# A change to a kernel

A Trainium2 kernel in Tile for eight cores. Each change is traced through the code before it is run; then its result is given, and at the end why.

## The inputs

From the reference program:

~~~python
D_MODEL = 1024
BATCH = 1
SEQ = 512
DEPTH = 1
CHUNK = 128
SGU_HEADS = 8
SGU_HEAD_DIM = D_MODEL // SGU_HEADS
SGU_WIDTH = SGU_HEADS * SGU_HEAD_DIM
POOL_WINDOWS = (2, 4, 8, 16)
POOL_GROUPS = len(POOL_WINDOWS)
POOL_WIDTH = D_MODEL
POOL_GROUP_DIM = POOL_WIDTH // POOL_GROUPS
N_BRANCHES = 2
SPLIT_SGU = 2 * SGU_WIDTH
SPLIT_POOL = SPLIT_SGU + POOL_WIDTH
IN_WIDTH = SPLIT_POOL + N_BRANCHES * D_MODEL
N_EXPERTS = 16
N_EXPERT_GROUPS = 4
EXPERTS_PER_GROUP = N_EXPERTS // N_EXPERT_GROUPS
TOP_K = 2
D_EXPERT = D_MODEL // 2
N_MOD = 6
EPS = 1e-6
kernel_name = 'hybrid_sgu_pool_grouped_moe_adaln'
_drawn_inputs = setup_float32
def setup_float32(seed: int = 0) -> dict:
    key = jax.random.key(0)
    ks = jax.random.split(key, 24)
    f32 = jnp.float32
    nrm = lambda k, shape, s: jax.random.normal(k, shape, f32) * s
    L, D = DEPTH, D_MODEL
    return {
        'x': nrm(ks[0], (BATCH, SEQ, D), 1.0),
        'c': nrm(ks[1], (BATCH, D), 1.0),
        'w_ada': nrm(ks[2], (L, D, N_MOD * D), 0.5 * D ** -0.5),
        'b_ada': nrm(ks[3], (L, N_MOD * D), 0.02),
        'norm_mix_g': 1.0 + nrm(ks[4], (L, D), 0.02),
        'w_in': nrm(ks[5], (L, D, IN_WIDTH), D ** -0.5),
        'v_norm_g': 1.0 + nrm(ks[6], (L, SGU_WIDTH), 0.02),
        'sgu_w': nrm(ks[7], (L, SGU_HEADS, CHUNK, CHUNK), CHUNK ** -0.5),
        'sgu_b': 1.0 + nrm(ks[8], (L, SGU_HEADS, CHUNK), 0.1),
        'pool_w': nrm(ks[9], (L, POOL_GROUPS, POOL_GROUP_DIM, POOL_GROUP_DIM), POOL_GROUP_DIM ** -0.5),
        'pool_scale': 1.0 + nrm(ks[10], (L, POOL_WIDTH), 0.1),
        'w_branch_a': nrm(ks[11], (L, SGU_WIDTH, D), SGU_WIDTH ** -0.5),
        'w_branch_b': nrm(ks[12], (L, POOL_WIDTH, D), POOL_WIDTH ** -0.5),
        'w_out': nrm(ks[13], (L, D, D), D ** -0.5),
        'norm_ffn_g': 1.0 + nrm(ks[14], (L, D), 0.02),
        'router_w': nrm(ks[15], (D, N_EXPERTS), D ** -0.5),
        'router_bias': nrm(ks[16], (N_EXPERTS,), 0.01),
        'w_exp_gate': nrm(ks[17], (L, N_EXPERTS, D, D_EXPERT), D ** -0.5),
        'w_exp_up': nrm(ks[18], (L, N_EXPERTS, D, D_EXPERT), D ** -0.5),
        'w_exp_down': nrm(ks[19], (L, N_EXPERTS, D_EXPERT, D), D_EXPERT ** -0.5),
        'final_norm_g': 1.0 + nrm(ks[20], (D,), 0.02),
    }
def setup_float32(seed=0):
    import zlib
    import numpy as np
    out = dict(_drawn_inputs(seed))
    spreads = {}
    factors = {'norm_mix_g': 6.159,
     'v_norm_g': 17.753,
     'final_norm_g': 8.116,
     'norm_ffn_g': 8.0,
     'router_bias': 4.248}
    for name, (base, spread) in spreads.items():
        noise = np.random.default_rng([zlib.crc32(name.encode()), seed]).standard_normal(out[name].shape)
        drawn = base * np.exp(spread * noise) if base else spread * noise
        out[name] = jnp.asarray(drawn.astype(out[name].dtype))
    for name, factor in factors.items():
        out[name] = (out[name] * factor).astype(out[name].dtype)
    return out
def setup_inputs():
    return {k: jnp.asarray(v).astype(jnp.bfloat16) for k, v in setup_float32(0).items()}
~~~

## The kernel

This version passes the check below. Parts that the changes do not touch are left out, as marked.

~~~python
import numpy as np
import ml_dtypes
from contextlib import ExitStack
import concourse.bass as bass
from concourse import mybir
AF = mybir.ActivationFunctionType
OP = mybir.AluOpType
AX = mybir.AxisListType
BF = mybir.dt.bfloat16
F32 = mybir.dt.float32
F16 = mybir.dt.float16
GROUP = [list(range(8))]
EPS = 1e-6
SYNC = mybir.DependencyInfo(mybir.DependencyClass.Sync, mybir.DependencyReason.DATA)
ALL = ("core_a", "core_b", "hbm")
QUAD = ("core_a", "core_b")
GROUPS = ("core_b", "hbm")
C = 160
NS = 4 * C
HS = (C - 64, 64)
OFF = (0, C - 64)
TS = (4 * HS[0] // 128, 4 * HS[1] // 128)
NT = sum(TS)
PART_SCALE = float(ml_dtypes.bfloat16((C - 0.3) / HS[0]))
assert PART_SCALE * HS[0] <= C < PART_SCALE * (HS[0] + 1)
CX = 512 - C
NX = 4 * CX
TX = NX // 128
I32 = mybir.dt.int32
def input_shard_spec():
    return {
        "c": (None, ALL),
        "w_ada": (None, ALL, None),
        "norm_ffn_g": (None, ALL),
        "v_norm_g": (None, ALL),
        "sgu_w": (None, ALL, None, None),
        "sgu_b": (None, ALL, None),
        "pool_w": (None, QUAD, None, "hbm"),
        "pool_scale": (None, ALL),
        "w_branch_a": (None, None, ALL),
        "w_branch_b": (None, None, ALL),
        "w_out": (None, None, ALL),
        "router_w": (ALL, None),
        "w_exp_gate": (None, GROUPS, None, "core_a"),
        "w_exp_up": (None, GROUPS, None, "core_a"),
        "w_exp_down": (None, GROUPS, "core_a", None),
        "final_norm_g": (ALL,),
    }
def _const_tables():
    bf = ml_dtypes.bfloat16
    i = np.arange(128)
    ident = np.eye(128, dtype=np.float32)
    causal_t = (i[:, None] <= i[None, :]).astype(np.float32)
    before = (i[:, None] < i[None, :]).astype(np.float32)
    ones = np.ones((128, 128), np.float32)
    mats = np.concatenate([ident, causal_t, before, ones], axis=1).astype(bf)
    band = np.zeros((4, 128, 4, 128), np.float32)
    for g, w in enumerate((2, 4, 8, 16)):
        d = i[None, :] - i[:, None]
        inside = ((d >= 0) & (d < w)).astype(np.float32)
        first = inside / np.minimum(i + 1, w)[None, :].astype(np.float32) - ident
        hi = first.astype(bf).astype(np.float32)
        band[g, :, 0] = hi
        band[g, :, 1] = first - hi
        band[g, :, 2] = inside / w - ident
        dp = d + 128
        band[g, :, 3] = ((dp >= 0) & (dp < w)).astype(np.float32) / w
    band = band.reshape(4 * 128, 512).astype(bf)
    slot_id = (512 * np.arange(4)[:, None] + np.arange(C)[None, :] + 1).reshape(-1)
    back = np.concatenate([slot_id.reshape(4, C)[:, o : o + n].reshape(-1) for o, n in zip(OFF, HS)])
    iota = np.broadcast_to(slot_id, (128, NS)).astype(np.float16)
    base = np.broadcast_to(np.tile(512 * np.arange(4) + 1, 4) / 128.0, (128, 16)).astype(np.float16)
    tie = np.where(np.arange(4)[:, None] <= np.arange(4)[None, :], -1e-30, 0.0).reshape(-1)
    small = tie.astype(np.float32)
    small = np.concatenate([np.broadcast_to(small, (128, small.size)), back.reshape(NT, 128).T], axis=1)
    parts = (mats, iota, base, small.astype(np.float32))
    bits = [np.ascontiguousarray(a).view(np.uint16) for a in parts]
    beyond = (512 * np.arange(4)[:, None] + C + np.arange(CX)[None, :] + 1).reshape(-1)
    iota_x = np.ascontiguousarray(np.broadcast_to(beyond, (128, NX)).astype(np.float16)).view(bf)
    pi_x = np.ascontiguousarray(beyond.reshape(TX, 128).T).astype(np.float32)
    return np.ascontiguousarray(np.concatenate(bits, axis=1)).view(bf), band, iota_x, pi_x
def kernel(tc, ins, outs):
    nc = tc.nc
    V, S, T, G = nc.vector, nc.scalar, nc.tensor, nc.gpsimd
    out = outs[0]
    tab_np, band_np, iota_np, pi_np = _const_tables()
    tab_d = nc.inline_tensor(tab_np, name="tab_c")
    band_d = nc.inline_tensor(band_np, name="band_c")
    iota_d = nc.inline_tensor(iota_np, name="iota_c")
    pi_d = nc.inline_tensor(pi_np, name="pi_c")
    es = ExitStack()
    sb = es.enter_context(tc.sbuf_pool(name="sb", bufs=1))
    wk = es.enter_context(tc.sbuf_pool(name="wk", bufs=2))
    dr = es.enter_context(tc.tile_pool(name="dr", bufs=1, space=bass.MemoryType.DRAM))
    pm = es.enter_context(tc.psum_pool(name="pm", bufs=8))
    def bank(shape=(128, 512), name="mm", dtype=F32):
        return pm.tile(list(shape), dtype, name=name, tag="mm")
    def after(dma, *insts):
        for i in insts:
            tc.add_manual_dep(dma.ins, i.ins.name, SYNC, reason="load order")
        return dma
    S.preload_act_table(AF.Gelu_apprx_tanh)
    cT = sb.tile([128, 1], BF, name="cT")
    nc.sync.dma_start(cT[:], ins["c"][0, :].rearrange("(p o) -> p o", o=1))
    wada = sb.tile([128, 6144], BF, name="wada", tag="wada")
    for m in range(2):
        nc.sync.dma_start(wada[:, m * 1024 : (m + 1) * 1024], ins["w_ada"][0, :, m * 1024 : (m + 1) * 1024])
    TW = 512 + NS + 16 + 32 + 2 * NT
    tab = sb.tile([128, TW], BF, name="tab")
    nc.sync.dma_start(tab[:, 0:128], tab_d[:, 0:128])
    ident, causal_t, before, ones = (tab[:, k * 128 : (k + 1) * 128] for k in range(4))
    iota = tab[:, 512 : 512 + NS].bitcast(F16)
    c_base = tab[:, 512 + NS : 528 + NS].bitcast(F16)
    small = tab[:, 528 + NS : TW].bitcast(F32)
    c_tie, c_pi = small[:, 0:16], small[:, 16 : 16 + NT]
    x = sb.tile([128, 4, 1024], BF, name="x", tag="big0")
    def load_x(ch):
        return nc.sync.dma_start(x[:, ch, :], ins["x"][0, ch * 128 : (ch + 1) * 128, :])
    load_x(0)
    load_x(1)
    bmix = sb.tile([128, 2, 8], BF, name="bmix")
    nc.sync.dma_start(bmix[:], ins["b_ada"][0, 0:2048].rearrange("(m p j) -> p m j", m=2, j=8))
    gmix = sb.tile([128, 8], BF, name="gmix")
    nc.sync.dma_start(gmix[:], ins["norm_mix_g"][0, :].rearrange("(p j) -> p j", j=8))
    load_x(2)
    pid = nc.sync.partition_id()
    grp = pid // 2
    tpid = T.partition_id()
    tgrp = tpid // 2
    texp = tpid % 4
    win_v = ins["w_in"][0, :, :].rearrange("(p j) e -> p j e", j=8)
    def win_tile(name, n):
        return sb.tile([128, 8, n], BF, name=name, tag=name)
    w_v, w_p, w_u, w_ga, w_gb = (
        win_tile(nm, n) for nm, n in (("w_v", 128), ("w_p", 128), ("w_u", 128), ("w_ga", 128), ("w_gb", 128))
    )
    hh8 = sb.tile([128, 8, 512], BF, name="hh8", tag="hh8")
    hl8 = sb.tile([128, 8, 512], F16, name="hl8", tag="hl8")
    hh = [hh8[:, j, :] for j in range(8)]
    hl = [hl8[:, j, :] for j in range(8)]
    band = sb.tile([128, 4, 128], BF, name="band")
    wpool = sb.tile([128, 2, 128], BF, name="wpool")
    rows2 = sb.tile([2, 128], BF, name="rows2")
    rows5 = sb.tile([5, 128], BF, name="rows5")
    sguw = sb.tile([128, 128], BF, name="sguw")
    sgub = sb.tile([128, 128], BF, name="sgub")
    wb, wa, wo = (sb.tile([128, 8, 128], BF, name=nm) for nm in ("wb", "wa", "wo"))
    rw = sb.tile([128, 16], BF, name="rw")
    rbias = sb.tile([128, 16], BF, name="rbias")
    fgrow = sb.tile([128, 128], BF, name="fgrow")
    paced = []
    def load(dst, src, *deps, q=nc.sync):
        paced.append(after(q.dma_start(dst, src), *deps, *paced[-3:-2]))
    def load_win(t, col, *deps):
        load(t[:], win_v[:, :, bass.ds(col, t.shape[2])], *deps)
    def load_kp(t, name, *deps):
        load(t[:], ins[name][0, :, :].rearrange("(p j) e -> p j e", j=8), *deps)
    wgu, wd = {}, {}
    def load_gate_up(e, *deps, tag=None, first=True, rest=True):
        if tag:
            t = sb.tile([128, 2, 8, 256], BF, name=f"wgu{e}", tag=tag)
        elif first:
            t = r_p[:].rearrange("p h r f -> p (h r f)")[:, e * 4096 : (e + 1) * 4096]
            t = t.rearrange("p (i j f) -> p i j f", i=2, j=8)
        else:
            t = wgu[e]
        wgu[e] = t
        gate, up = (ins[nm][0, e, :, :].rearrange("(p j) f -> p j f", j=8) for nm in ("w_exp_gate", "w_exp_up"))
        if first and rest:
            load(t[:, 0], gate, *deps)
        elif first:
            load(t[:, 0, 0:3], gate[:, 0:3], *deps)
        else:
            load(t[:, 0, 3:8], gate[:, 3:8], *deps)
        if rest:
            load(t[:, 1], up, *deps)
    def load_down(es_, tag, q=nc.sync):
        t = sb.tile([128, len(es_), 2, 1024], BF, name=f"wd{es_[0]}", tag=tag)
        for n, e in enumerate(es_):
            load(t[:, n], ins["w_exp_down"][0, e, :, :].rearrange("(a p) d -> p a d", p=128), q=q)
            wd[e] = t[:, n]
    def loads_1(dep):
        for half in range(2):
            j = slice(4 * half, 4 * half + 4)
            load(w_v[:, j, :], win_v[:, j, bass.ds(pid * 128 + 1024, 128)], *([] if half else [dep]))
        load_win(w_p, pid * 128 + 2048)
        load_win(w_u, pid * 128)
        load_win(w_ga, pid * 128 + 3072)
        load(band[:], band_d[bass.ds(grp * 128, 128), :].rearrange("p (k q) -> p k q", k=4))
        nc.sync.dma_start(wpool[:], ins["pool_w"][0, 0, :, :].rearrange("(j p) e -> p j e", p=128))
        load(wada[:, 2048:4096], ins["w_ada"][0, :, 2048:4096])
        load(wada[:, 4096:6144], ins["w_ada"][0, :, 4096:6144])
        load(tab[:, 128:], tab_d[:, 128:])
    def loads_rms():
        nc.sync.dma_start(rms_d[:, :], rstdx[:])
        load_win(w_gb, pid * 128 + 4096)
        nc.sync.dma_start(sguw[:], ins["sgu_w"][0, 0, :, :])
        nc.sync.dma_start(rows2[0:1, :], ins["v_norm_g"][:, :])
        nc.sync.dma_start(rows2[1:2, :], ins["pool_scale"][:, :])
        nc.sync.dma_start(rrow[:], rms_d[:, :].rearrange("p c -> (p c)").partition_broadcast(128))
        nc.sync.dma_start(rows5[0:1, :], ins["norm_ffn_g"][:, :])
        nc.sync.dma_start(
            rows5[1:5, :], ins["b_ada"][0, 2048:6144].rearrange("(m q) -> m q", m=4)[:, bass.ds(pid * 128, 128)]
        )
        nc.sync.dma_start(sgub[:], ins["sgu_b"][0, 0, :].partition_broadcast(128))
    def loads_2(dep):
        load_kp(wa, "w_branch_a", dep)
        load_kp(wb, "w_branch_b")
        nc.sync.dma_start(rw[:], ins["router_w"][:, :])
        nc.sync.dma_start(rbias[:], ins["router_bias"][:].partition_broadcast(128))
    def loads_3(dep):
        load_kp(wo, "w_out", dep)
        nc.sync.dma_start(fgrow[:], ins["final_norm_g"][:].partition_broadcast(128))
    r_mod = sb.tile([128, 8, 16], F32, name="r_mod")
    r_m2 = sb.tile([128, 8, 4], F32, name="r_m2")
    r_st = sb.tile([128, 8, 24], F32, name="r_st")
    r_ya = sb.tile([128, 2, 8, 512], BF, name="r_ya")
    r_yb = [sb.tile([128, 8, 512], BF, name=f"r_yb{i}") for i in range(2)]
    r_p = sb.tile([128, 2, 8, 512], BF, name="r_p")
    r_mg = [sb.tile([128, 8, 256], BF, name=f"r_mg{i}") for i in range(3)]
    r_mg3 = sb.tile([128, 2, 8, 128], BF, name="r_mg3")
    r_sl = sb.tile([128, 8, 16], F32, name="r_sl")
    r_rt = [sb.tile([128, 8, 17 * n], F32, name=f"r_rt{i}") for i, n in enumerate((2, 1, 1))]
    r_x = [sb.tile([128, 8, n], BF, name=f"r_x{i}") for i, n in enumerate(HS)]
    r_y = [sb.tile([128, 8, n], BF, name=f"r_y{i}") for i, n in enumerate(HS)]
    r_o = [sb.tile([128, 8, 128], BF, name=f"r_o{i}") for i in range(4)]
    r_ss = [sb.tile([128, 8, n], F32, name=f"r_ss{i}") for i, n in enumerate((1, 1, 2))]
    def pieces(t):
        return 2 if len(t.shape) == 4 else 1
    class Exchange:
        def __init__(self, cc, tiles):
            self.cc, self.sem = cc, {}
            sems = list(cc.sems)
            for t in tiles:
                self.sem[id(t)] = [sems.pop() for _ in range(pieces(t))]
        def run(self, dst, src, **pattern):
            sem = self.sem[id(dst)].pop()
            if len(dst.shape) == 4:
                dst = dst[:, 1 - len(self.sem[id(dst)])]
            flat = dst[:].rearrange("p r f -> p (r f)") if "sizes" in pattern else dst[:]
            inc = self.cc.remote_dma_broadcast_einops(flat, src, remote_sem=sem, **pattern)
            self.cc.wait_inc(sem, inc, acquire=[dst[:]])
        def gather(self, dst, src):
            self.run(dst, src, repeat="R p f -> S p R f")
        def gather_pj(self, dst, src):
            self.run(dst, src, repeat="R (q j) f -> S (R q) (j f)", sizes={"j": 8})
        def alltoall(self, dst, src):
            self.run(dst, src, rearrange="R p (S d) -> S p R d")
        def alltoall_pj(self, dst, src):
            self.run(dst, src, rearrange="R (q j) (S f) -> S (R q) (j f)", sizes={"j": 8, "S": 8})
    arrive = [r_mod, r_m2, r_st, r_ya, *r_yb, r_p, *r_mg, r_mg3, r_sl, *r_rt, *r_x]
    E = mybir.EngineType
    es.enter_context(tc.manual_schedule(engines={E.PE, E.Activation, E.DVE, E.Pool, E.SP}))
    main = tc.collective(replica_groups=GROUP, shared_outs=[t[:] for t in arrive], sems=sum(map(pieces, arrive)))
    ex = Exchange(main.__enter__(), arrive)
    mhalf = sb.tile([128, 4], F32, name="mhalf")
    G.memset(mhalf[:], -0.5)
    part_scale = sb.tile([128, 128], BF, name="part_scale")
    G.memset(part_scale[:], PART_SCALE)
    cwz = sb.tile([128, 4, 128], BF, name="cwz")
    G.memset(cwz[:], 0.0)
    ones32 = sb.tile([128, 128], F32, name="ones32")
    G.memset(ones32[:], 1.0)
    eps1 = sb.tile([128, 1], F32, name="eps1")
    G.memset(eps1[:], EPS)
    def rsqrt(dst, src, n):
        G.tensor_tensor(dst, src, mhalf[:, 0:n], OP.pow)
    def rsqrt_mean(dst, ssq, l):
        S.activation(l, ssq, AF.Ln, scale=1.0 / 1024, bias=eps1[:])
        S.activation(dst, l, AF.Exp, scale=-0.5)
    def lo16(ap):
        return ap.bitcast(F16)
    wz = sb.tile([128, 640], BF, name="wz")
    V.memset(wz[:], 0.0)
    cth = sb.tile([128, 1], F32, name="cth")
    S.activation(cth[:], cT[:], AF.Tanh, scale=0.5)
    cact = sb.tile([128, 1], F32, name="cact")
    V.scalar_tensor_tensor(cact[:], cth[:], 1.0, cT[:], OP.add, OP.mult)
    cact2 = sb.tile([128, 2], F16, name="cact2")
    V.tensor_scalar(cact2[:, 0:1], cact[:], 0.5, None, OP.mult)
    V.scalar_tensor_tensor(cact2[:, 1:2], cact[:], 0.5, cact2[:, 0:1], OP.mult, OP.subtract)
    def warm(n, *deps):
        ps = bank(name="warm") if n else None
        for i in range(n):
            mm = T.matmul(ps[:], wz[:, 0:128], wz[:, 128:640], start=True, stop=True)
            if i == 0:
                after(mm, *deps)
    ssx = sb.tile([128, 4], F32, name="ssx")
    junk = sb.tile([128, 1024], BF, name="junk", tag="f2")
    junk2 = sb.tile([128, 1024], BF, name="junk2", tag="ug")
    for ch in (0, 2):
        S.activation(junk[:], x[:, ch, :], AF.Square, accum_out=ssx[:, ch : ch + 1])
    warm(6)
    ps_md = bank((128, 16, 32), "ps_md")
    cact32 = cact2[:].unsqueeze(1).to_broadcast([128, 16, 2])
    for m in range(2):
        w = wada[:, m * 1024 : (m + 1) * 1024].rearrange("p (q j) -> p j q", j=8)
        for j in range(8):
            mm = T.matmul(ps_md[:, m * 8 + j, :], w[:, j, :], cact32, start=True, stop=True)
        if m == 0:
            after(load_x(3), mm)
            warm(1)
    mods = sb.tile([128, 16], F32, name="mods")
    got_mods = V.tensor_reduce(mods[:], ps_md[:, :, 0:2], axis=AX.X, op=OP.add)
    ex.gather(r_mod, mods[:])
    loads_1(got_mods)
    V.scalar_tensor_tensor(junk2[:], x[:, 1, :], 1.0, x[:, 1, :], OP.mult, OP.mult, accum_out=ssx[:, 1:2])
    xps = [bank((128, 2, 512), f"xps{i}", BF) for i in range(4)]
    for ch in range(4):
        warm((2, 0, 0, 0)[ch])
        for j in (0, 4, 1, 5, 2, 6, 3, 7):
            T.transpose(
                xps[j % 4][:, j // 4, ch * 128 : (ch + 1) * 128],
                x[:, ch, :].rearrange("t (p j) -> t j p", j=8)[:, j, :], ident,
            )
    mod1 = sb.tile([128, 16], F32, name="mod1")
    V.tensor_reduce(mod1[:], r_mod[:].rearrange("p r f -> p f r"), axis=AX.X, op=OP.add)
    V.tensor_tensor(mod1[:], mod1[:], bmix[:].rearrange("p m j -> p (m j)"), OP.add)
    amix = sb.tile([128, 8], F32, name="amix")
    V.scalar_tensor_tensor(amix[:], mod1[:, 8:16], 1.0, gmix[:], OP.add, OP.mult)
    sh2 = sb.tile([128, 8, 2], F16, name="sh2")
    msx = sb.tile([128, 4], F32, name="msx")
    rstdx = sb.tile([128, 4], F32, name="rstdx")
    ps_v = bank(name="ps_v")
    vb = sb.tile([128, 128], F32, name="vb")
    ps_sc = bank((128, 4, 2), "ps_sc")
    def shift_col(n, w):
        for k in range(8):
            T.matmul(ps_sc[:, n, :], w[:, k, :], sh2[:, k, :], start=(k == 0), stop=(k == 7))
    vcol = sb.tile([128, 1], F32, name="vcol")
    vdiag = sb.tile([128, 128], F32, name="vdiag")
    ps_vb = bank((128, 128), "ps_vb")
    rms_d = dr.tile([128, 4], F32, name="rms_d")
    def v_shift():
        shift_col(0, w_v)
        V.tensor_reduce(vcol[:], ps_sc[:, 0, :], axis=AX.X, op=OP.add)
        V.tensor_scalar(vdiag[:], ident, vcol[:], None, OP.mult)
    hk = {k: sb.tile([128, 512], F32, name=f"hk{k}", tag=t) for k, t in ((2, "f0"), (6, "f1"))}
    def hi_in(k):
        ps, a = xps[k % 4][:, k // 4, :], amix[:, k : k + 1]
        if k in hk:
            S.activation(hk[k][:], ps, AF.Copy, scale=a)
            G.tensor_copy(hh[k], hk[k][:])
            G.tensor_tensor(hl[k], hk[k][:], hh[k], OP.subtract)
        elif k == 1:
            V.tensor_scalar(hh[k], ps, a, None, OP.mult)
        else:
            S.activation(hh[k], ps, AF.Copy, scale=a)
    def lo_in(k):
        V.scalar_tensor_tensor(hl[k], xps[k % 4][:, k // 4, :], amix[:, k : k + 1], hh[k], OP.mult, OP.subtract)
# ... lines 351 to 359 left out
    def v_in(ns):
        for n in ns:
            i, k = "hl".index(vseq[n][0]), int(vseq[n][1])
            for ch in range(4):
                c = slice(ch * 128, (ch + 1) * 128)
                T.matmul(
                    ps_v[:, c], (hh, hl)[i][k][:, c], w_v[:, k, :],
                    start=(n == 0 and ch == 0), stop=(n == 15), skip_group_check=True,
                )
# ... lines 369 to 385 left out
    rrow = sb.tile([128, 512], F32, name="rrow", tag="rrow")
    loads_rms()
    shift_col(1, w_u)
    vpre = sb.tile([128, 4, 128], F32, name="vpre", tag="f0")
    vg = sb.tile([128, 4, 128], F32, name="vg", tag="vg")
    st = sb.tile([128, 24], F32, name="st")
# ... lines 392 to 400 left out
    pTh = sb.tile([128, 4, 128], BF, name="pTh")
    pTl = sb.tile([128, 4, 128], F16, name="pTl")
    def pool_in(ch):
        ps = bank((128, 128))
        for k in range(8):
            for i, h in enumerate((hh, hl)):
                T.matmul(
                    ps[:], h[k][:, ch * 128 : (ch + 1) * 128], w_p[:, k, :],
                    start=(k == 0 and i == 0), stop=(k == 7 and i == 1),
                )
        S.activation(pTh[:, ch, :], ps[:], AF.Copy, scale=rstdx[:, ch : ch + 1])
        V.scalar_tensor_tensor(pTl[:, ch, :], ps[:], rstdx[:, ch : ch + 1], pTh[:, ch, :], OP.mult, OP.subtract)
    def pool_window(hf):
# ... lines 414 to 423 left out
        pq = sb.tile([128, 512], BF, name=f"pq{hf}")
# ... lines 425 to 432 left out
    scol = sb.tile([128, 3], F32, name="scol")
    V.tensor_reduce(scol[:, 0:1], ps_sc[:, 1, :], axis=AX.X, op=OP.add)
    mv = sb.tile([128, 4, 2], F32, name="mv")
    for ch in range(4):
        V.bn_aggr(mv[:, ch, :], r_st[:, :, ch * 6 : ch * 6 + 6])
    vv = sb.tile([128, 4], F32, name="vv")
    V.tensor_scalar(vv[:], mv[:, :, 1], EPS, None, OP.add)
    rstdv = sb.tile([128, 4], F32, name="rstdv")
    rsqrt(rstdv[:], vv[:], 4)
    def chan_major(w, ps=None, ks=range(8)):
        ps = ps or bank()
        for k in ks:
            for i, h in enumerate((hh, hl)):
                T.matmul(ps[:], w[:, k, :], h[k], start=(k == 0 and i == 0), stop=(k == 7 and i == 1))
        return ps
# ... lines 448 to 451 left out
    pw, prow2, prow5 = ps_t[:, 0:128], ps_t[:, 128:130], ps_t[:, 130:135]
    T.transpose(pw, sguw[:], ident)
    T.transpose(prow2, rows2[:], ident[0:2, 0:2])
    T.transpose(prow5, rows5[:], ident[0:5, 0:5])
    for ch in range(4):
        T.transpose(ps_t[:, 136 + ch * 128 : 264 + ch * 128], x[:, ch, bass.ds(tpid * 128, 128)], ident)
    ps_m2 = bank((128, 8, 4, 2), "ps_m2")
    for s in range(8):
# ... lines 460 to 463 left out
    def mix(hf):
# ... lines 465 to 472 left out
        yb = sb.tile([128, 512], BF, name=f"yb{hf}")
# ... lines 474 to 477 left out
    wsT = sb.tile([128, 128], BF, name="wsT")
    def times_rms(dst, ps):
        V.tensor_tensor(
            dst[:].rearrange("q (c p) -> q c p", c=4), ps[:].rearrange("q (c p) -> q c p", c=4),
            rrow[:].rearrange("q (p c) -> q c p", c=4), OP.mult,
        )
    vn = sb.tile([128, 4, 128], F32, name="vn", tag="f0")
    vnh = sb.tile([128, 4, 128], BF, name="vnh")
    vnl = sb.tile([128, 4, 128], F16, name="vnl")
# ... lines 487 to 490 left out
    upre = sb.tile([128, 512], F32, name="upre", tag="f1")
    times_rms(upre, ps_u)
    ug = sb.tile([128, 512], F32, name="ug", tag="ug")
    S.activation(ug[:], upre[:], AF.Gelu_apprx_tanh, bias=scol[:, 0:1])
    cols2 = sb.tile([128, 2], F32, name="cols2")
    V.tensor_copy(cols2[:], prow2)
    vng, psc = cols2[:, 0:1], cols2[:, 1:2]
    V.tensor_tensor(wsT[:], pw, causal_t, OP.mult)
    cols5 = sb.tile([128, 5], F32, name="cols5")
    V.tensor_copy(cols5[:], prow5)
    mods2 = sb.tile([128, 32], F32, name="mods2")
    V.tensor_reduce(mods2[:], ps_m2[:].rearrange("p s m i -> p (s m) i"), axis=AX.X, op=OP.add)
    ex.alltoall(r_m2, mods2[:])
    mix(0)
    xT = sb.tile([128, 512], BF, name="xT")
    S.activation(xT[:], ps_t[:, 136:648], AF.Copy)
    ps_s = bank()
    for ch in range(4):
        o = ps_s[:, ch * 128 : (ch + 1) * 128]
        T.matmul(o, vnh[:, ch, :], wsT[:], start=True, stop=False)
        T.matmul(o, vnl[:, ch, :], wsT[:], start=False, stop=True)
    sg = sb.tile([128, 512], F32, name="sg", tag="f2")
    V.scalar_tensor_tensor(
        sg[:].rearrange("p (a b) -> p a b", a=4), ps_s[:].rearrange("p (a b) -> p a b", a=4), vng,
        sgub[:].unsqueeze(1).to_broadcast([128, 4, 128]), OP.mult, OP.add,
    )
    ya = sb.tile([128, 2, 512], BF, name="ya", tag="ya")
    for hf in range(2):
        c = slice(hf * 256, (hf + 1) * 256)
        V.tensor_tensor(sg[:, c], sg[:, c], ug[:, c], OP.mult)
        S.activation(ya[:, hf, 0:256], sg[:, c], AF.Copy)
    for hf in range(2):
        c = slice(hf * 256, (hf + 1) * 256)
        got_ya = V.tensor_tensor(lo16(ya[:, hf, 256:512]), sg[:, c], ya[:, hf, 0:256], OP.subtract)
        ex.gather_pj(r_ya, ya[:, hf])
    chan_major(w_ga, ps_ga, range(2))
    gffn, bown = cols5[:, 0:1], cols5[:, 1:5]
    chan_major(w_ga, ps_ga, range(2, 4))
    mix(1)
    shift_col(2, w_ga)
    shift_col(3, w_gb)
    V.tensor_reduce(scol[:, 1:3], ps_sc[:, 2:4, :], axis=AX.X, op=OP.add)
    got_sc = V.tensor_scalar(scol[:, 1:3], scol[:, 1:3], 0.5, None, OP.mult)
    ident32 = sb.tile([128, 128], F32, name="ident32")
    G.tensor_copy(ident32[:], ident)
    rw32 = sb.tile([128, 16], F32, name="rw32")
    V.tensor_copy(rw32[:], rw[:])
    b4 = rbias[:].rearrange("p (g e) -> p g e", g=4)
    pairb = sb.tile([128, 4, 6], F32, name="pairb")
    def pair_sums(dst, src, shape):
        V.tensor_tensor(dst[:, :, 0:2], src[:, :, 0::2], src[:, :, 1::2], OP.add)
        V.tensor_tensor(
            dst[:, :, 2:6].rearrange("p g (a b) -> p g a b", a=2),
            src[:, :, 0:2].unsqueeze(3).to_broadcast([128, shape, 2, 2]),
            src[:, :, 2:4].unsqueeze(2).to_broadcast([128, shape, 2, 2]), OP.add,
        )
    pair_sums(pairb[:], b4, 4)
    mod = sb.tile([128, 4], F32, name="mod")
    V.tensor_reduce(mod[:], r_m2[:].rearrange("p r f -> p f r"), axis=AX.X, op=OP.add)
    V.tensor_tensor(mod[:], mod[:], bown, OP.add)
    shf, gf = mod[:, 1:2], mod[:, 3:4]
    gmh = sb.tile([128, 1], F32, name="gmh")
    V.tensor_scalar(gmh[:], mod[:, 0:1], 0.5, None, OP.mult)
    gp = sb.tile([128, 1], F32, name="gp")
    V.scalar_tensor_tensor(gp[:], mod[:, 2:3], 1.0, gffn, OP.add, OP.mult)
    rwg = sb.tile([128, 16], F32, name="rwg")
    V.tensor_scalar(rwg[:], rw[:], gp[:], None, OP.mult)
    shb = sb.tile([128, 128], F32, name="shb")
    V.tensor_scalar(shb[:], ones, shf, None, OP.mult)
    gfd = sb.tile([128, 128], BF, name="gfd")
    G.tensor_scalar(gfd[:], ident, gf, None, OP.mult)
    def gate(n, ps):
        pre = sb.tile([128, 512], F32, name=f"gpre{n}", tag=f"f{n}")
        times_rms(pre, ps)
        t = sb.tile([128, 512], F32, name=f"gate{n}")
        S.activation(t[:], pre[:], AF.Tanh, scale=0.5, bias=scol[:, n + 1 : n + 2])
        return t
    chan_major(w_ga, ps_ga, range(4, 8))
    ta = gate(0, ps_ga)
    ps_gb = chan_major(w_gb)
    tb = gate(1, ps_gb)
    S.preload_act_table_set("natural_log_exp_and_others")
    m2 = sb.tile([128, 512], F32, name="m2", tag="f2")
    def branch_a(qt):
        c = slice(qt * 128, (qt + 1) * 128)
        ps_a = bank((128, 128))
        for k in range(8):
            for i in range(2):
                r = r_ya[:, qt // 2, k, i * 256 + (qt % 2) * 128 : i * 256 + (qt % 2) * 128 + 128]
                T.matmul(ps_a[:], wa[:, k, :], lo16(r) if i else r, start=(k == 0 and i == 0), stop=(k == 7 and i == 1))
        V.scalar_tensor_tensor(m2[:, c], ta[:, c], 1.0, ps_a[:], OP.add, OP.mult)
    def branch_b(t0, n):
        c = slice(t0, t0 + n)
        ps_b = bank((128, n))
        for k in range(8):
            for i in range(2):
                r = r_yb[t0 // 256][:, k, i * 256 + t0 % 256 : i * 256 + t0 % 256 + n]
                T.matmul(ps_b[:], wb[:, k, :], lo16(r) if i else r, start=(k == 0 and i == 0), stop=(k == 7 and i == 1))
        m1 = sb.tile([128, n], F32, name=f"m1_{t0}")
        V.scalar_tensor_tensor(m1[:], tb[:, c], 1.0, ps_b[:], OP.add, OP.mult)
        V.tensor_tensor(m1[:], m1[:], m2[:, c], OP.add)
        mg = sb.tile([128, 2 * n], BF, name=f"mg{t0}")
        S.activation(mg[:, 0:n], m1[:], AF.Copy)
        got_mg = V.tensor_tensor(lo16(mg[:, n : 2 * n]), m1[:], mg[:, 0:n], OP.subtract)
        ex.gather_pj(r_mg[t0 // 128] if n == 128 else r_mg3, mg[:])
        return got_mg
    for qt in range(4):
        branch_a(qt)
        if qt < 3:
            got_mg = branch_b(qt * 128, 128)
        if qt == 0:
            loads_3(got_mg)
    for t0 in (384, 448):
        got_mg = branch_b(t0, 64)
    ps_sl = bank((128, 16), "ps_sl")
    T.matmul(ps_sl[:], shb[:], rw32[:], start=True, stop=True)
    slp = sb.tile([128, 16], F32, name="slp")
    V.tensor_copy(slp[:], ps_sl[:])
    ex.gather(r_sl, slp[:])
    load_gate_up(0, got_mg)
    shl = sb.tile([128, 16], F32, name="shl")
    x1 = sb.tile([128, 512], F32, name="x1", tag="vg")
    rt = sb.tile([128, 4, 17], F32, name="rt")
    xsq = sb.tile([128, 4, 128], F32, name="xsq", tag="rrow")
    ps_lg = [bank((128, n, 17), f"ps_lg{i}") for i, n in enumerate((2, 1, 1))]
    parts = (slice(0, 2), slice(2, 3), slice(3, 4))
    def out_proj(t0, n):
        c = slice(t0, t0 + n)
        ps_o = bank((128, n))
        for k in range(8):
            for i in range(2):
                r = (r_mg[t0 // 128] if n == 128 else r_mg3[:, t0 % 128 // 64])[:, k, i * n : (i + 1) * n]
                T.matmul(ps_o[:], wo[:, k, :], lo16(r) if i else r, start=(k == 0 and i == 0), stop=(k == 7 and i == 1))
        V.scalar_tensor_tensor(x1[:, c], ps_o[:], gmh[:], xT[:, c], OP.mult, OP.add)
        S.activation(xsq[:].rearrange("p a b -> p (a b)")[:, c], x1[:, c], AF.Square)
    def partials(qt):
        xq = x1[:, qt * 128 : (qt + 1) * 128]
        lq = ps_lg[max(qt - 1, 0)][:, qt if qt < 2 else 0, :]
        T.matmul(lq[:, 0:16], xq, rwg[:], start=(qt != 1), stop=True, skip_group_check=True)
        return T.matmul(lq[:, 16:17], xsq[:, qt, :], ones32[:, 0:1], start=False, stop=True, skip_group_check=True)
    def send_partials(h):
        c = parts[h]
        got = V.tensor_copy(rt[:, c, :], ps_lg[h][:])
        ex.gather(r_rt[h], rt[:, c, :].rearrange("p c e -> p (c e)"))
        return got
    out_proj(0, 128)
    out_proj(128, 128)
    partials(0)
    out_proj(256, 128)
    out_proj(384, 64)
    partials(1)
    send_partials(0)
    out_proj(448, 64)
    partials(2)
    send_partials(1)
    got_rt = partials(3)
    send_partials(2)
    ps_x2 = [bank((128, 128), f"ps_x2{i}") for i in range(4)]
    for qt in range(4):
        T.matmul(ps_x2[qt][:], x1[:, qt * 128 : (qt + 1) * 128], ident32[:], start=True, stop=True)
    V.tensor_reduce(shl[:], r_sl[:].rearrange("p r f -> p f r"), axis=AX.X, op=OP.add)
    load_gate_up(1, got_rt)
    load_gate_up(2, tag="hh8")
    load_gate_up(3, tag="hl8", rest=False)
    R = sb.tile([128, 4, 17], F32, name="R")
    def t4(name, n=4, dt=F32):
        return sb.tile([128, 4, n], dt, name=name)
    rstd2, ln2, mxn, sm = (sb.tile([128, 4], F32, name=n) for n in ("rstd2", "ln2", "mxn", "sm_"))
    lg, ez, sel = t4("lg", 16), t4("ez", 16), t4("sel", 16)
    pair = sb.tile([128, 16, 6], F32, name="pair")
    pairs = sb.tile([128, 4, 24], F32, name="pairs")
    score = t4("score")
    E4 = sb.tile([128, 4, 4, 4], F32, name="E4")
    Mb = sb.tile([128, 16], BF, name="Mb")
    last = {}
    def r_squares(n):
        v = r_rt[n][:].rearrange("p r (c e) -> p c e r", e=17)
        V.tensor_reduce(R[:, parts[n], 16:17], v[:, :, 16:17, :], axis=AX.X, op=OP.add)
    def r_rms(c, h):
        rsqrt_mean(rstd2[:, c], R[:, c, 16], ln2[:, c])
    def r_logits(n):
        v = r_rt[n][:].rearrange("p r (c e) -> p c e r", e=17)
        last["R"] = V.tensor_reduce(R[:, parts[n], 0:16], v[:, :, 0:16, :], axis=AX.X, op=OP.add)
    def r_scale(c, h):
        for ch in (2 * h, 2 * h + 1):
            V.scalar_tensor_tensor(lg[:, ch], R[:, ch, 0:16], rstd2[:, ch : ch + 1], shl[:], OP.mult, OP.add)
    def r_max(c, h):
        V.tensor_reduce(mxn[:, c], lg[:, c], axis=AX.X, op=OP.max, negate=True)
        for ch in (2 * h, 2 * h + 1):
            S.activation(ez[:, ch], lg[:, ch], AF.Exp, bias=mxn[:, ch : ch + 1])
    def r_pair1(c, h):
        e4 = ez[:, c].rearrange("p c (g e) -> p (c g) e", g=4)
        pr = pair[:, 8 * h : 8 * h + 8]
        V.tensor_tensor(pr[:, :, 0:2], e4[:, :, 0::2], e4[:, :, 1::2], OP.add)
        V.tensor_reduce(sm[:, c], ez[:, c], axis=AX.X, op=OP.add)
    def r_pair2(c, h):
        e4 = ez[:, c].rearrange("p c (g e) -> p (c g) e", g=4)
        V.tensor_tensor(
            pair[:, 8 * h : 8 * h + 8, 2:6].rearrange("p g (a b) -> p g a b", a=2),
            e4[:, :, 0:2].unsqueeze(3).to_broadcast([128, 8, 2, 2]),
            e4[:, :, 2:4].unsqueeze(2).to_broadcast([128, 8, 2, 2]), OP.add,
        )
        V.tensor_tensor(
            pairs[:, c], pairb[:].rearrange("p g s -> p (g s)").unsqueeze(1).to_broadcast([128, 2, 24]),
            sm[:, c].unsqueeze(2).to_broadcast([128, 2, 24]), OP.mult,
        )
    def r_pair3(c, h):
        pr = pair[:, 8 * h : 8 * h + 8]
        V.tensor_tensor(pr, pr, pairs[:, c].rearrange("p c (g s) -> p (c g) s", g=4), OP.add)
    def r_score(c, h):
        V.tensor_reduce(score[:, c].rearrange("p c g -> p (c g)"), pair[:, 8 * h : 8 * h + 8], axis=AX.X, op=OP.max)
    def r_diff(c, h):
        V.tensor_tensor(
            E4[:, c], score[:, c].unsqueeze(3).to_broadcast([128, 2, 4, 4]),
            score[:, c].unsqueeze(2).to_broadcast([128, 2, 4, 4]), OP.subtract,
        )
    def r_wins(c, h):
        V.tensor_tensor(
            E4[:, c], E4[:, c], c_tie.rearrange("p (a b) -> p a b", a=4).unsqueeze(1).to_broadcast([128, 2, 4, 4]),
            OP.is_gt,
        )
    def r_mask(c, h):
        V.tensor_reduce(Mb[:, 8 * h : 8 * h + 8].rearrange("p (c g) -> p c g", c=2), E4[:, c], axis=AX.X, op=OP.min)
    order = (
        (0, r_max), (1, r_scale, r_max),
        (0, r_pair1, r_pair2, r_pair3), (1, r_pair1, r_pair2), (0, r_score), (1, r_pair3), (0, r_diff),
        (1, r_score), (0, r_wins), (1, r_diff), (0, r_mask), (1, r_wins, r_mask),
# ... lines 718 to 732 left out
    x1n = sb.tile([128, 4, 128], BF, name="x1n")
# ... lines 734 to 741 left out
    tmp = sb.tile([128, 16, 4], F32, name="tmp")
    tmg = sb.tile([128, 16, 4], F32, name="tmg")
    two = sb.tile([128, 4, 2, 4], F32, name="two")
    selg, pg, rk, cw = t4("selg"), t4("pg"), t4("rk"), t4("cw")
    ca = sb.tile([128, 4, 4, 4], F32, name="ca")
    cs = sb.tile([128, 4], F32, name="cs")
    cwb = cwz[:, :, 0:4]
    dg2 = sb.tile([128, 4, 128], F16, name="dg2")
# ... lines 750 to 758 left out
    part = dict(skip_group_check=True)
    T.matmul(ps_k[:], ones, c_base, start=True, stop=False, **part)
    for ch in range(4):
        m = Mb[:, 4 * ch : 4 * ch + 4]
        T.matmul(ps_k[:, 4 * ch : 4 * ch + 4], before, m, start=False, stop=(ch == 3), **part)
        for later in range(ch + 1, 4):
            T.matmul(ps_k[:, 4 * later : 4 * later + 4], ones, m, start=False, stop=False, **part)
    ps_top = bank((128, 2, 4), "ps_top")
    for ch in range(4):
        T.matmul(ps_top[:, 0, :], ones, Mb[:, ch * 4 : ch * 4 + 4], start=(ch == 0), stop=(ch == 3), **part)
    for ch in range(2):
        T.matmul(ps_top[:, 1, :], part_scale[:], Mb[:, ch * 4 : ch * 4 + 4], start=False, stop=(ch == 1), **part)
    warm(1)
    Q = sb.tile([128, 16], F32, name="Q")
    V.tensor_tensor(Q[:], ps_k[:], Mf, OP.mult)
    top = sb.tile([128, 1], F32, name="top")
    V.tensor_reduce(top[:], ps_top[:], axis=AX.XY, op=OP.max)
    slot = sb.tile([128, 4], F32, name="slot")
    V.tensor_reduce(slot[:], Q[:].rearrange("p (c g) -> p c g", c=4), axis=AX.X, op=OP.add)
    P = sb.tile([128, 4, NS], BF, name="P", tag="big0")
    Pv = P[:].rearrange("p a (g c) -> p a g c", g=4)
    iotav = iota.rearrange("p (g c) -> p g c", g=4)
    cuts = [slice(OFF[h], OFF[h] + HS[h]) for h in range(2)]
    def permutation(h, ch):
        return V.tensor_scalar(Pv[:, ch, :, cuts[h]], iotav[:, :, cuts[h]], slot[:, ch : ch + 1], None, OP.is_equal)
    for ch in range(4):
        permutation(0, ch)
    for ch in range(4):
        S.activation(dg2[:, ch, :], ident, AF.Copy, scale=slot[:, ch : ch + 1])
    flag = sb.tile([128, 1], I32, name="flag")
    xs_all = sb.tile([128, 8 * C], BF, name="xs", tag="xs")
    xs = [xs_all[:, 8 * OFF[h] : 8 * OFF[h] + 8 * HS[h]] for h in range(2)]
    def sort_slots(h):
        ps = [bank((128, 2, HS[h]), f"ps_xs{h}{i}") for i in range(2)]
        for ch in range(4):
            for g in range(4):
                T.matmul(
                    ps[g // 2][:, g % 2, :], x1n[:, ch, :], Pv[:, ch, g, cuts[h]],
                    start=(ch == 0 and g % 2 == 0), stop=(ch == 3), skip_group_check=True,
                )
        return ps
    def twice(h, i, ps):
        dst = xs[h].rearrange("p (s g c) -> p g s c", g=4, s=2)[:, 2 * i : 2 * i + 2]
        src = ps[i][:].unsqueeze(2).to_broadcast([128, 2, 2, HS[h]])
        if i:
            return S.activation(dst, src, AF.Identity, scale=gp[:], bias=shf)
        return V.tensor_scalar(dst, src, gp[:], shf, OP.mult, OP.add)
# ... lines 806 to 814 left out
    twice(1, 1, ps_xs[1])
    V.tensor_reduce(pg[:], tmp[:].rearrange("p (c g) e -> p c e g", c=4), axis=AX.X, op=OP.add)
    other = selg[:].unsqueeze(2).to_broadcast([128, 4, 4, 4])
    mine = selg[:].unsqueeze(3).to_broadcast([128, 4, 4, 4])
# ... lines 819 to 824 left out
    load_down([3], "wd3")
    V.tensor_reduce(rk[:], ca[:], axis=AX.X, op=OP.add)
    V.scalar_tensor_tensor(cw[:], rk[:], 2.5, pg[:], OP.is_gt, OP.mult)
    V.tensor_reduce(cs[:], cw[:], axis=AX.X, op=OP.add)
    V.reciprocal(cs[:], cs[:])
    V.tensor_tensor(cwb, cw[:], cs[:].unsqueeze(2).to_broadcast([128, 4, 4]), OP.mult)
    twice(1, 0, ps_xs[1])
    ex.alltoall_pj(r_x[1], xs[1])
    srow = sb.tile([128, 640], F16, name="srow")
    PT = [w[:, k : k + 4, :].rearrange("p k n -> p (k n)") for w in (w_v, w_p, w_ga) for k in (0, 4)]
    ps_sr = bank()
    T.matmul(ps_sr[:], ones, dg2[:].rearrange("p a b -> p (a b)"), start=True, stop=True)
    S.activation(srow[:, 0:512], ps_sr[:], AF.Copy)
    cwr = sb.tile([128, 4, C], BF, name="cwr")
    cw4 = sb.tile([128, C], BF, name="cw4")
# ... lines 840 to 842 left out
    def weight_rows():
        ps_cw = bank((128, C))
        for ch in range(4):
            T.matmul(
                ps_cw[:], cwz[:, ch, :],
                Pv[:, ch, bass.ds(texp, 1), :].rearrange("p o c -> p (o c)"), start=(ch == 0), stop=(ch == 3),
            )
        S.activation(cw4[:], ps_cw[:], AF.Copy)
    def spread_rows():
        for e2 in range(2):
            ps = bank((128, 2, C))
            for e in range(2):
                one = ident[:, 2 * e2 + e : 2 * e2 + e + 1].to_broadcast([128, 128])
                T.matmul(ps[:, e, :], one, cw4[:], start=True, stop=True)
            S.activation(cwr[:, 2 * e2 : 2 * e2 + 2, :], ps[:], AF.Copy)
    main.__exit__(None, None, None)
    over = nc.values_load(flag[0:1, 0:1], min_val=0, max_val=1)
    def beyond():
# ... lines 861 to 874 left out
        pix = sb.tile([128, TX], F32, name="pix")
        cwx4 = sb.tile([4, CX], BF, name="cwx4")
        nc.sync.dma_start(iox, iota_d[:, :])
        nc.sync.dma_start(pix[:], pi_d[:, :])
        with tc.collective(replica_groups=GROUP, shared_outs=[rx2, ry2], sems=2) as cc:
            more = Exchange(cc, [rx2, ry2])
# ... lines 881 to 898 left out
            for e in range(4):
                ps = bank((128, CX))
                T.matmul(ps[:], ident[0:4, e : e + 1].to_broadcast([4, 128]), cwx4[:], start=True, stop=True)
                V.tensor_copy(cwx[:, e, :], ps[:])
            for t in range(TX):
# ... lines 904 to 940 left out
    yt_all = sb.tile([128, 8 * C], BF, name="yt", tag="xs")
    yts = [yt_all[:, 8 * OFF[h] : 8 * OFF[h] + 8 * HS[h]].rearrange("p (s c) -> p s c", s=8) for h in range(2)]
    ys = sb.tile([128, 4 * HS[0]], BF, name="ys")
    ysT = sb.tile([128, NT, 128], BF, name="ysT")
    sso = sb.tile([128, 4], F32, name="sso")
    snd = [sb.tile([128, 128], BF, name=f"snd{ch}") for ch in range(4)]
    ssr = sb.tile([128, 4], F32, name="ssr")
    rso = sb.tile([128, 4], F32, name="rso")
    act_t = [sb.tile([128, C], BF, name=f"act{i}") for i in range(8)]
    ots = [sb.tile([128, 8, 128], BF, name=f"ot{ch}", tag=("gate0", "gate1", "qh", "ya")[ch]) for ch in range(4)]
    ln3 = sb.tile([128, 4], F32, name="ln3")
    def rest(tail, early):
        def expert_in(e, a, h):
            ps = bank((128, 2, HS[h]))
            for i in range(2):
                for k in range(8):
                    T.matmul(
                        ps[:, i, :], wgu[e][:, i, k, a * 128 : (a + 1) * 128], r_x[h][:, k, :],
                        start=(i == 0 and k == 0), stop=(k == 7), skip_group_check=True,
                    )
            return ps
        def expert_mul(ps, h):
            sgl = wk.tile([128, HS[h]], BF, name=f"sgl{h}")
            S.activation(sgl[:], ps[:, 0, :], AF.Silu)
            su = wk.tile([128, HS[h]], BF, name=f"su{h}", bufs=4)
            V.tensor_tensor(su[:], sgl[:], ps[:, 1, :], OP.mult)
            return su
        def expert_act(e, a, h, su):
            V.tensor_tensor(act_t[2 * e + a][:, cuts[h]], su[:], cwr[:, e, cuts[h]], OP.mult)
        def experts(es_, h):
            for e in es_:
                for a in range(2):
                    expert_act(e, a, h, expert_mul(expert_in(e, a, h), h))
# ... lines 974 to 999 left out
        def pair_halves(h):
            return (r_y[h][:, 4 * i : 4 * i + 4, :].rearrange("p g c -> p (g c)") for i in range(2))
        def add_pair(h):
            V.tensor_tensor(ys[:], *pair_halves(h), OP.add)
# ... lines 1004 to 1017 left out
        def unsort(h, ch):
            for t in range(h * TS[0], h * TS[0] + TS[h]):
                T.matmul(
                    ps_x2[ch][:], PT[t][:, ch * 128 : (ch + 1) * 128], ysT[:, t, :],
                    start=False, stop=True, skip_group_check=True,
                )
        spans = (slice(0, 1), slice(1, 2), slice(2, 4))
        def done(n):
            chs = range(4)[spans[n]]
            for ch in chs:
                jk = wk.tile([128, 128], BF, name="jk")
                S.activation(jk[:], ps_x2[ch][:], AF.Square, accum_out=sso[:, ch : ch + 1])
            for ch in chs:
                V.tensor_tensor(snd[ch][:], ps_x2[ch][:], fgrow[:], OP.mult)
            tail.gather(r_ss[n], sso[:, spans[n]])
            for ch in chs:
                tail.gather(r_o[ch], snd[ch][:])
        def squares(n):
            V.tensor_reduce(ssr[:, spans[n]], r_ss[n][:].rearrange("p r c -> p c r"), axis=AX.X, op=OP.add)
        def root(n):
            c = spans[n]
            rsqrt_mean(rso[:, c], ssr[:, c], ln3[:, c])
        def rms(n):
            squares(n)
            root(n)
        def store(ch, n=1):
            for i in range(n):
                r = slice(i * 8 // n, (i + 1) * 8 // n)
                V.tensor_scalar(ots[ch][:, r], r_o[ch][:, r], rso[:, ch : ch + 1], None, OP.mult)
                nc.sync.dma_start(
                    out[0, ch * 128 : (ch + 1) * 128, r.start * 128 : r.stop * 128],
                    ots[ch][:, r].rearrange("p r d -> p (r d)"),
                )
# ... lines 1051 to 1071 left out
        def first_chunk():
            unsort(0, 0)
            if early:
                done(0)
            S.preload_act_table_set("natural_log_exp_and_others")
# ... lines 1077 to 1103 left out
    def to_the_end(early):
        arrive = [*r_y, *r_ss, *r_o]
        with tc.collective(replica_groups=GROUP, shared_outs=[t[:] for t in arrive], sems=len(arrive)) as cc:
            rest(Exchange(cc, arrive), early)
# ... lines 1108 to 1114 left out
~~~

## The check

Each version is built for the chip and then run in the instruction-level simulator with its race detector on. The run must end, and the outputs must be finite and agree with the reference within bounds. A version can fail by a data race, a semaphore race, a deadlock, NaN or inf, wrong values, a read of memory that it has not written, or a refusal by the build. The simulator fills memory that was never written with NaN and refuses most reads of bytes that still belong to an earlier tile. Tile gives a tile its slot at its first write; tiles of one tag take their slots in the order in which the code first writes them, while other ready work may be reordered; a deadlock over slots is found when the kernel is built.

## Change 1, to the kernel above

~~~diff
--- before.py
+++ after.py
@@ -190,18 +190,18 @@
         nc.sync.dma_start(wpool[:], ins["pool_w"][0, 0, :, :].rearrange("(j p) e -> p j e", p=128))
         load(wada[:, 2048:4096], ins["w_ada"][0, :, 2048:4096])
         load(wada[:, 4096:6144], ins["w_ada"][0, :, 4096:6144])
-        load(tab[:, 128:], tab_d[:, 128:])
+        load(tab[:, 128:256], tab_d[:, 128:256])
     def loads_rms():
         nc.sync.dma_start(rms_d[:, :], rstdx[:])
         load_win(w_gb, pid * 128 + 4096)
         nc.sync.dma_start(sguw[:], ins["sgu_w"][0, 0, :, :])
         nc.sync.dma_start(rows2[0:1, :], ins["v_norm_g"][:, :])
         nc.sync.dma_start(rows2[1:2, :], ins["pool_scale"][:, :])
-        nc.sync.dma_start(rrow[:], rms_d[:, :].rearrange("p c -> (p c)").partition_broadcast(128))
         nc.sync.dma_start(rows5[0:1, :], ins["norm_ffn_g"][:, :])
         nc.sync.dma_start(
             rows5[1:5, :], ins["b_ada"][0, 2048:6144].rearrange("(m q) -> m q", m=4)[:, bass.ds(pid * 128, 128)]
         )
+        nc.sync.dma_start(rrow[:], rms_d[:, :].rearrange("p c -> (p c)").partition_broadcast(128))
         nc.sync.dma_start(sgub[:], ins["sgu_b"][0, 0, :].partition_broadcast(128))
     def loads_2(dep):
         load_kp(wa, "w_branch_a", dep)
@@ -607,6 +607,7 @@
     slp = sb.tile([128, 16], F32, name="slp")
     V.tensor_copy(slp[:], ps_sl[:])
     ex.gather(r_sl, slp[:])
+    load(tab[:, 256:], tab_d[:, 256:], got_mg)
     load_gate_up(0, got_mg)
     shl = sb.tile([128, 16], F32, name="shl")
     x1 = sb.tile([128, 512], F32, name="x1", tag="vg")
~~~

### Trace

1. The hunks, in order.
   - `loads_1`: the last load shrinks from `tab[:, 128:]` to `tab[:, 128:256]`, same table columns. It stays one `load`, so `paced` keeps its length there.
   - `loads_rms`: the DMA that broadcasts `rms_d` into `rrow` moves below the two `rows5` DMAs and stays above `sgub`. The tiles are `rrow` (tag `rrow`), `rms_d` in DRAM and `rows5`.
   - After `ex.gather(r_sl, slp[:])`: a new `load(tab[:, 256:], tab_d[:, 256:], got_mg)`, ahead of `load_gate_up(0, got_mg)`. It appends one entry to `paced`.

2. Does the `rrow` move break an order? `nc.sync.dma_start(rms_d[:, :], rstdx[:])` still comes first in `loads_rms`, and the read of `rms_d` comes later in the code, so Tile tracks the read-after-write and adds the semaphore wait. The Trainium skill's DMA page says two DMAs on one queue are not ordered by the queue, so that wait is what counts, and it remains. The `rows5` DMAs write rows 0 and 1 to 4, which no neighbour touches. The first printed readers of `rrow`, in `times_rms`, come later than `loads_rms()`. The move closes.

3. Which columns does each piece of `tab` hold? With `C = 160`, `NS = 640`. `HS = (96, 64)`, so `TS = (3, 2)` and `NT = 5`. `TW = 512 + 640 + 16 + 32 + 10 = 1210`. By `tab[:, k * 128 : (k + 1) * 128] for k in range(4)`: `ident` is 0:128, `causal_t` 128:256, `before` 256:384, `ones` 384:512. `iota` is 512:1152, `c_base` 1152:1168, `small` 1168:1210. The three loads, 0:128, 128:256 and 256:1210, cover all of it without a gap. Slices of source and destination match in shape.

4. Is the new load itself sound? It adds a dependency on `got_mg`, the subtract of the last `branch_b(448, 64)`, and on `paced[-3]`. Both are earlier in the code. It feeds none of `got_mg`'s predecessors by a declared dependency, so no cycle appears. Entry `paced[-3]` for later loads shifts by one, always to an earlier load. No deadlock is found here.

5. Who reads columns 256 and up, and where? Late readers: `before`, `ones` and `c_base` in the `ps_k` matmuls, `c_tie` in `r_wins`, `iota` in `permutation`, `ones` also in `ps_top` and `ps_sr`. All stand after the new load, so Tile orders them behind it. `causal_t` is read by `V.tensor_tensor(wsT[:], pw, causal_t, OP.mult)`, whose columns are loaded in `loads_1`. These close.

6. Is there any reader of `ones` before the new load? The line `V.tensor_scalar(shb[:], ones, shf, None, OP.mult)` stands right after `rwg`, ahead of `gate(0, ps_ga)`, of every `branch_a` and `branch_b`, and of the new load. It reads `tab[:, 384:512]` on 128 partitions. At that point the only printed writes to `tab` are 0:128 and 128:256. Before the change, `load(tab[:, 128:], ...)` in `loads_1` covered those columns.

7. Could the load still land first? In code order the read precedes the write, so Tile records write-after-read: the load waits for `shb`, never the reverse. Independently, the load waits for `got_mg`, on the vector queue, which runs behind `shb` under the manual schedule; the skill's PSUM page gives VectorE's queue as strict FIFO. So `ones` is unwritten at the read on every schedule.

8. What do those bytes hold? `tab` is allocated from pool `sb` without a shared tag, and its slot belongs to it since the write of 0:128, so the bytes are its own but never written: NaN in the simulator. `shb` would be NaN, then `T.matmul(ps_sl[:], shb[:], rw32[:], ...)`, `slp`, `r_sl` and `shl` on all cores. The NaN is a consequence of the unwritten read.

9. Left-out lines (such as 369 to 385) may contain other uses of these columns; they are not needed for the finding.

10. Weighing: the `rrow` move and the dependency chain are clean. The read of `ones` by `shb` ahead of its only load is certain on every schedule and comes before any other effect. The forecast is a failure by a read of never-written memory, with NaN in the router logits as its trace if the read itself is let through.

Verdict before the run: it reads memory that it has not written, or goes out of bounds (chance of passing: 2 in 100).

### Result

The version read memory that it had not written, or went out of bounds.

~~~text
concourse.bass_interp.WorkerFailure: Worker process crashed during simulation: 1 (exit code 1), 3 (exit code 1), 5 (exit code 1), 7 (exit code 1)
Worker 1 raised RuntimeError: Attempt to read data for sbuf tensor tab_111 (id: 8) accessed memory that's uninitialized
(The other workers' errors are in this exception's `raised`, and on stderr.)
~~~

## Trying a fix

Step 6 found this fault: `tab_111 (id: 8)` fits `tab`, read through `ones`, columns 384:512, for `shb`; workers 1, 3, 5 and 7 crashed and the quoted error is worker 1's. Columns 256:512 must return to `loads_1`, also covering other matrix readers; 512: stays late.

~~~diff
--- before.py
+++ after.py
@@ -191,5 +191,5 @@
         load(wada[:, 2048:4096], ins["w_ada"][0, :, 2048:4096])
         load(wada[:, 4096:6144], ins["w_ada"][0, :, 4096:6144])
-        load(tab[:, 128:256], tab_d[:, 128:256])
+        load(tab[:, 128:512], tab_d[:, 128:512])
     def loads_rms():
         nc.sync.dma_start(rms_d[:, :], rstdx[:])
@@ -608,5 +608,5 @@
     V.tensor_copy(slp[:], ps_sl[:])
     ex.gather(r_sl, slp[:])
-    load(tab[:, 256:], tab_d[:, 256:], got_mg)
+    load(tab[:, 512:], tab_d[:, 512:], got_mg)
     load_gate_up(0, got_mg)
     shl = sb.tile([128, 16], F32, name="shl")
~~~

The three loads 0:128, 128:512 and 512:1210 cover `tab` without a gap, and `ones` is written ahead of `shb`. Printed readers of `iota`, `c_base` and `c_tie` all follow the late load. No tile, semaphore or `paced` entry is added, and the `rrow` move stays. The remaining risk is a left-out early reader of the late columns, or a second fault hidden by the first; both look unlikely. Chance of passing: 93 in 100.

The patched version passed the check.

The patched version passed, but was not run on a chip. The run confirms that 128:512 early and 512: late suffice; it does not show which reader raised the error. The patch cures the fault: `ones` is written ahead of `shb`. It gives up postponing `before`, 256:384, whose printed readers stand after the late load; the printed lines require only 384:512 to return, not all of 256:512. Another place to mend is `shb`, which could read `ones32`, though left-out readers of `ones` might remain.

## Why change 1 failed

Tile follows code order: a load written after a read has to wait for that read, never the read for the load. So each column of a packed table needs its load ahead of its first reader. Before the change, `load(tab[:, 128:], tab_d[:, 128:])` in `loads_1` gave `ones` that protection. `shb` is the only printed reader of `ones` ahead of the late load.

A run on a chip would go wrong too (not run): by the code order `shb` would be built from whatever SBUF held, and through `ps_sl`, `slp` and `r_sl` it enters the router logits.

The trace in hindsight. The forecast was right. Steps 6 and 7 decided it.

Recounted: `TS` = (3, 2), `NT` = 5, `TW` = 1210, and the column ranges of step 3 hold. Step 4 is loose about `paced[-3]`: only the next three loads get a different entry, and it is one place later than before, though still a load that stands earlier in the code.

Step 9 set left-out lines aside, and steps 5 and 6 list only readers that are printed, so an unseen earlier reader of `ones` stays possible; the message, naming just `tab`, does not exclude one. The patched version would serve such a reader too, if it stands after `loads_1`. The doubt whether the unwritten read is refused or passes on as NaN is settled: it is refused. The `rrow` move stands unchanged in the patched version.

To carry over. When one load of a packed constant table is split and part is postponed, list every reader of each column range and check that the first one stands after the load that now writes it; a later load in code order is made to wait for the read, not the reverse.
